# A change to a kernel

A Trainium2 kernel in Tile. Each change is traced through the code before it is run; then its result is given, and at the end why.

## The inputs

From the reference program:

~~~python
D_MODEL = 1024
BATCH = 1
SEQ = 512
DEPTH = 1
D_CONV = 512
CONV_K = 3
N_HEADS = 8
HEAD_DIM = 64
D_ATTN = N_HEADS * HEAD_DIM
N_IDX_HEADS = 8
IDX_DIM = 64
TOPK_MAX = 256
Q_BLOCK = 128
N_BUCKETS = 32
MAX_EXACT = 16
MAX_DISTANCE = 128
D_FF = -(-8 * D_MODEL // (3 * 256)) * 256
EPS = 1e-6
PROJ_SIZES = (
    D_CONV, D_CONV, D_CONV,
    D_ATTN, HEAD_DIM, HEAD_DIM,
    N_IDX_HEADS * IDX_DIM, IDX_DIM,
    N_IDX_HEADS,
    D_MODEL, D_MODEL,
)
N_PROJ = int(sum(PROJ_SIZES))
PROJ_SPLITS = [int(v) for v in np.cumsum(PROJ_SIZES)[:-1]]
QK_NOPE_DIM = 64
QK_ROPE_DIM = 32
V_HEAD_DIM = 64
Q_LORA_RANK = 384
KV_LORA_RANK = 256
ROPE_BASE = 10000.0
QK_DIM = QK_NOPE_DIM + QK_ROPE_DIM
ATTN_WIDTH = N_HEADS * V_HEAD_DIM
CONV_CHANNELS = 512
CONV_KERNEL = 31
N_GROUPS = 4
EXPERTS_PER_GROUP = 8
TOP_K_IN_GROUP = 2
D_EXPERT = 128
SPLIT_POINTS = tuple(int(v) for v in np.cumsum([Q_LORA_RANK, KV_LORA_RANK, QK_ROPE_DIM, 2 * CONV_CHANNELS]))
def setup_inputs(seed=0):
    out = dict(first_inputs(seed))
    for name, value in second_inputs(seed + 1).items():
        if name != "x":
            out[name + "_2"] = value
    return out
def setup_inputs(seed=0):
    import zlib
    import numpy as np
    out = dict(_drawn_inputs(seed))
    spreads = {}
    factors = {'b_gate': 8.0,
     'g_ffn': 3.578,
     'ada_b_2': 3.328,
     'norm1_g_2': 8.0,
     'norm2_g_2': 5.184,
     'q_norm_g_2': 8.0,
     'kv_norm_g_2': 8.0,
     'conv_b_2': 8.0,
     'conv_ln_g_2': 8.0,
     'conv_ln_b_2': 8.0,
     'router_group_b_2': 8.0,
     'router_expert_b_2': 7.902,
     'final_norm_g_2': 2.764}
    for name, (base, spread) in spreads.items():
        noise = np.random.default_rng([zlib.crc32(name.encode()), seed]).standard_normal(out[name].shape)
        drawn = base * np.exp(spread * noise) if base else spread * noise
        out[name] = __import__('jax').numpy.asarray(drawn.astype(out[name].dtype))
    for name, factor in factors.items():
        out[name] = (out[name] * factor).astype(out[name].dtype)
    return out
~~~

## The kernel

This version passes the check below. Parts that the changes do not touch are left out, as marked.

~~~python
import math
from contextlib import ExitStack
from itertools import chain
import numpy as np
import concourse.bass as bass
import concourse.tile as tile
from concourse import mybir
F32 = mybir.dt.float32
F32R = mybir.dt.float32r
I32 = mybir.dt.int32
ACT = mybir.ActivationFunctionType
ALU = mybir.AluOpType
AX = mybir.AxisListType
PSUM = bass.MemoryType.PSUM
P = 128
S = 512
D = 1024
NB = 4
DB = 8
EPS = 1e-6
NEG = -1e30
FB = 22
NG = 16 + 8
NL = 4
TAP = (0, 4, 6, 8, 8, 8, 8, 8)
LNK = 1
LNQ = 1
XD = 3
GK = 5
GQ = 4
UQ = {}
TAG = 6
GV = 3
LNG = ()
GCN = 11
GLA = (3, 0, 0, 0, 0, 0, 0, 0)
CO = (0, 0, 1, 1, 1, 1, 1, 1)
HIN = 1
PV1 = ()
PV2 = (0, 2)
NB_ = 33
NT_ = 7
NC_ = 35
HO2 = 1
HO1 = 0
NP2 = (0, 2)
HON = "ho"
STA = 1
GB1 = (1, 1, 1, 1, 1, 1, 1, 1, 0, 0)
NGA = 4
SC = (4, 4, 99, 4)
TOP = 3
GA1 = (0, 0, 0, 1, 0, 1, 0, 1, 1, 0)
NW = 9
NX = 9
NR = 12
NM = 7
NQ = 3
AHEAD = 2
FUR = 10
XQ = 2
FLY = 3
ADA = (0,0,0,0,0,0,4,4), 16
EXA = (0, 0, 3, 3)
EXP = (3, 0, 0, 3, 3, 3, 3, 0)
BF16 = mybir.dt.bfloat16
def tile_blocks(W, cols, K, mc):
    W = W[:, cols]
    M = W.shape[1] // P
    return np.ascontiguousarray(
        W.reshape(K, P, M // mc, mc, P).transpose(2, 1, 3, 0, 4))
def fcol(v):
    return np.ascontiguousarray(v.reshape(-1, P).T)
def rel_bucket_np(n):
    n = np.maximum(n, 0)
    large = 16 + (np.log(np.maximum(n, 1).astype(np.float32) / np.float32(16))
                  / np.float32(math.log(8)) * np.float32(16)).astype(np.int32)
    return np.where(n < 16, n, np.minimum(large, 31))
V1 = {}
_o = 0
for _n, _w in [("g_mix", 8), ("b_gate", 16), ("conv_w", 12), ("g_ffn", 8), ("g_final", 8)]:
    V1[_n] = _o
    _o += _w
NV1 = _o
V2 = {}
_o = 0
for _n, _w in [("norm1_g", 8), ("norm2_g", 8), ("q_norm_g", 3), ("kv_norm_g", 2), ("conv_w", 124),
               ("conv_b", 4), ("ln_g", 4), ("ln_b", 4), ("c", 8), ("ada_b", 48), ("g_fin", 8)]:
    V2[_n] = _o
    _o += _w
NV2 = _o
def arrays(i):
    a = {}
    cat = np.concatenate
    a["xT"] = np.ascontiguousarray(i["x"][0].T.reshape(DB, P, S).transpose(1, 0, 2))
    W = i["w_in"][0]
    r = np.arange
    idx = cat([r(2688, 2752), r(2688, 2752), r(2176, 2688), r(2048, 2112),
               r(2048, 2112), r(1536, 2048)])
    a["w_qk"] = tile_blocks(W, idx, DB, 1)
# ... lines 101 to 122 left out
    W = i["w_in_2"][0]
# ... lines 124 to 154 left out
    a["pos"] = np.ascontiguousarray(pos)
    a["posc"] = np.ascontiguousarray(pos.reshape(NB, P).T)
    cw = i["conv_w_2"][0]
    a["vec2"] = cat([fcol(i["norm1_g_2"][0]), fcol(i["norm2_g_2"][0]), fcol(i["q_norm_g_2"][0]),
                     fcol(i["kv_norm_g_2"][0]),
                     np.ascontiguousarray(cw.T.reshape(4, P, 31).transpose(1, 0, 2)).reshape(P, 124),
                     fcol(i["conv_b_2"][0]), fcol(i["conv_ln_g_2"][0]), fcol(i["conv_ln_b_2"][0]),
                     fcol(i["c_2"][0]), fcol(i["ada_b_2"][0]), fcol(i["final_norm_g_2"])], 1)
    cst = np.zeros((P, 896), np.float32)
    cst[:, :128] = np.eye(P)
    cst[:, 128:256] = 1.0 / D
    cst[:, 256:384] = r(P)[:, None] < r(P)[None, :]
    cst[:, 768:896] = np.where(r(P)[None, :] <= r(P)[:, None], 0.0, NEG)
    a["cst"] = cst
    mc = np.zeros((P, 264), np.float32)
    mc[:, 0:8] = 8.0 - r(8)
    mc[:, 8:40] = 128.0 * (r(32) // 16 * 8 + r(32) % 8) + 64.0 * (r(32) // 8 % 2)
    mc[:, 40:72] = 2048.0 - 64.0 - mc[:, 8:40]
    mc[:, 72:88] = r(16)
    mc[:, 88:112] = r(NG)
    mc[:, 112:240] = r(P)
    mc[:, 240:264] = np.stack([r(P)[:, None] + 0 * r(8), r(P)[:, None] * 0 + r(8) % NB, np.ones((P, 8))],
                              2).reshape(P, 24)
    a["moec"] = mc
    inv = (np.float32(10000.0) ** (-r(0, 32, 2, dtype=np.float32) / np.float32(32))).astype(np.float32)
    rc = np.zeros((P, 4), np.float32)
    rc[64:, 0] = np.tile(inv, 4)
    rc[64:96, 1] = 0.25
    rc[64:96, 2] = np.float32(math.pi / 2)
    rc[64:, 3] = 1.0
    rc[96:112, 3] = -1.0
    a["rc"] = rc
    oh = np.zeros((32, 640), np.float32)
    d = 511 - r(640)
    oh[rel_bucket_np(d), r(640)] = 1.0
    a["oh"] = oh
    return a
def build(tc, A, out, taps=None):
    nc = tc.nc
    ctx = ExitStack()
    E = ctx.enter_context
    kpool = E(tc.tile_pool(name="kp", bufs=1))
    dram = E(tc.tile_pool(name="dr", bufs=1, space=bass.MemoryType.DRAM))
    wpool = E(tc.tile_pool(name="w", bufs=1))
    psp = E(tc.tile_pool(name="ps", bufs=1, space=PSUM))
    lpool_cm = tc.tile_pool(name="l", bufs=1, side="right")
    lpool = lpool_cm.__enter__()
    epool_cm = tc.tile_pool(name="e", bufs=1)
    epool = epool_cm.__enter__()
    V, G = nc.vector, nc.gpsimd
    TT, STT, TS = V.tensor_tensor, V.scalar_tensor_tensor, V.tensor_scalar
    act = nc.scalar.activation
    mm = nc.tensor.matmul
    keep = tc.keep_in_program_order
    BUFS = {"b": NB_, "t": NT_, "c": NC_}
    LATE = {"h", "x", "ah", "v", "cc", "m2"}
    EARLY = {"xg", "q", "sc", "mk", "cv", "e", "p", "mA", "hid", "rt", "yc", "lat", "qn", "kn", "kp", "k", "u", "qa", "ka", "q2", "cm", "vv", "im", "ho"}
    late = []
    def blk(name, dt=F32):
        if late:
            return late[0].tile([P, S], dt, tag="t", bufs=3, name=name)
        pool, tag = (lpool, "b") if name in LATE else (epool, "c") if name in EARLY else (lpool, "t")
        return pool.tile([P, S], dt, tag=tag, bufs=BUFS[tag], name=name)
    def psum(tag, name=None):
        return psp.tile([P, S], F32, tag=tag, bufs={"mm": 3, "lg": 2, "tp": 2, "po": 1}[tag],
                        name="p" + (name or tag))
    def raw_tile(name="raw", dt=F32):
        return wpool.tile([P, D], dt, tag="w", bufs=NW, name=name)
    def f(t):
        return t.bitcast(F32)
    def const(name, shape, dt=F32, src=None):
        t = kpool.tile(list(shape), dt, name=name)
        nc.sync.dma_start(t, A[name] if src is None else src)
        return t
    vec = const("vec1", (P, NV1))
    cst = kpool.tile([P, 384], F32, name="cst")
    ident, ones = cst[:, 0:128], cst[:, 128:256]
    one1 = kpool.tile([P, P], F32, name="one1")
    G.memset(one1, 1.0)
    def vcol(n, j, w=1):
        o = V1[n] + j
        return vec[:, o:o + w]
    def vcol2(n, j, w=1):
        o = V2[n] + j
        return vec2[:, o:o + w]
    def split(v, hi, lo, scale=None, eng=None):
        if scale is None:
            act(hi, v, ACT.Copy)
            (eng or V).tensor_tensor(lo, v, f(hi), ALU.subtract)
        else:
            act(hi, v, ACT.Copy, scale=scale)
            STT(lo, v, scale, f(hi), ALU.mult, ALU.subtract)
    def pair_of(name):
        return blk(name, F32R), blk(name, F32R)
    def spill(t):
        d = dram.tile([P, S], F32, name="spill%d" % len(spills))
        spills.append(d)
        nc.sync.dma_start(d, t)
        return d
    spills = []
    def fetch(d, name):
        t = blk(name)
        nc.sync.dma_start(t, d)
        return t
    def wload(src, n):
        raw = raw_tile()
        nc.sync.dma_start(raw[:, :n], src)
        return raw
    def wsplit(raw, n, eng=None):
        wh, wl = raw_tile("wh", F32R), raw_tile("wl", F32R)
        act(wh[:, :n], raw[:, :n], ACT.Copy)
        (eng or G).tensor_tensor(wl[:, :n], raw[:, :n], f(wh[:, :n]), ALU.subtract)
        return wh, wl
    def mm3(ps, wh, wl, o, K, xs, M=P, first=True, last=True):
        n = 3 * K
        j = 0
        for w, i in ((wh, 0), (wh, 1), (wl, 0)):
            for k in range(K):
                mm(ps, w[:, o + k * M:o + (k + 1) * M], xs[k][i],
                   start=(first and j == 0), stop=(last and j == n - 1))
                j += 1
    def dense(name, K, xs, evac, src=None, m0=0, lead=0, eng=None, raws=None,
              loaded=None):
        src = A[name] if src is None else src
        C, _, mc = src.shape[:3]
        c0 = lead // mc
        if lead:
            ws, pss = [], []
            for c in range(c0):
                raw = raws[c] if raws else wload(src[c].rearrange("p m k c -> p (m k c)"), mc * K * P)
                if loaded:
                    loaded(c, raw)
                w = wsplit(raw, mc * K * P, eng)
                for j in range(mc):
                    ws.append((*w, j * K * P))
                    pss.append(psum("mm", name))
            yield
            for k in range(K):
                for (wh, wl, o), ps in zip(ws, pss):
                    o += k * P
                    mm(ps, wh[:, o:o + P], xs[k][0], start=(k == 0), stop=False)
                    mm(ps, wh[:, o:o + P], xs[k][1], start=False, stop=False)
                    mm(ps, wl[:, o:o + P], xs[k][0], start=False, stop=(k == K - 1))
            yield
            for m, ps in enumerate(pss):
                evac(m0 + m, ps)
                yield
        for c in range(c0, C):
            w = src[c].rearrange("p m k c -> p (m k c)")
            if K <= DB:
                raw = wload(w, mc * K * P)
                if loaded:
                    loaded(c, raw)
                wh, wl = wsplit(raw, mc * K * P)
                for j in range(mc):
                    ps = psum("mm", name)
                    mm3(ps, wh, wl, j * K * P, K, xs)
                    evac(m0 + c * mc + j, ps)
                    yield
            else:
                ps = psum("mm", name)
                for k0, k1 in ((0, 6), (6, K)):
                    n = (k1 - k0) * P
                    wh, wl = wsplit(wload(w[:, k0 * P:k1 * P], n), n)
                    mm3(ps, wh, wl, 0, k1 - k0, xs[k0:k1], first=(k0 == 0), last=(k1 == K))
                evac(m0 + c, ps)
                yield
    def go(g, between=None):
        for i, _ in enumerate(g):
            if between:
                between(i)
    def rsqrt4(v, new, out=None):
        u, y = new(), new()
        TS(y.bitcast(I32), v.bitcast(I32), -0.5, float(0x5F3759DF), ALU.mult, ALU.add)
        for n in range(3):
            TT(u, v, y, ALU.mult)
            STT(u, u, -0.5, y, ALU.mult, ALU.mult)
            STT(y if n < 2 or out is None else out, u, 1.5, y, ALU.add, ALU.mult)
        return y if out is None else out
    def four(name="r4"):
        return kpool.tile([P, NB], F32, tag="r4", bufs=12, name=name)
    def spread(r4, out=None):
        dg = blk("s")
        ps = psum("tp", "spread")
        for b in range(NB):
            o = slice(b * P, (b + 1) * P)
            TS(dg[:, o], ident, r4[:, b:b + 1], None, ALU.mult)
            mm(ps[:, o], one1, dg[:, o])
        out = blk("s") if out is None else out
        act(out, ps, ACT.Copy)
        return out
    def rstd_of(ms, scale=1.0, out=None):
        a = four()
        TS(a, ms[:, :NB], scale, EPS, ALU.mult, ALU.add)
        return spread(rsqrt4(a, four), out)
    class Ssq:
        def __init__(self, eng=None):
            self.acc, self.eng = None, eng or V
        def add(self, t, scale=1.0):
            if self.acc is None:
                self.acc = blk("acc")
                act(self.acc, t, ACT.Square, scale=scale)
            else:
                sq = blk("sq")
                act(sq, t, ACT.Square, scale=scale)
                self.eng.tensor_tensor(self.acc, self.acc, sq, ALU.add)
        def done(self, *more):
            ps = psum("tp", "ssq")
            ts = self.acc, *more
            for b in range(NB):
                for i, t in enumerate(ts):
                    mm(ps[:, b:b + 1], t[:, b * P:(b + 1) * P], ones[:, 0:1], start=(i == 0),
                       stop=(i == len(ts) - 1), skip_group_check=True)
            return ps
    x = [blk("x") for _ in range(DB)]
    first = []
    for k in range(DB):
        nc.sync.dma_start(x[k], A["xT"][:, k])
        if k in (0, 2, 4):
            first.append(wload(A["w_qk"][k // 2].rearrange("p m k c -> p (m k c)"), D))
    nc.sync.dma_start(cst[:, :256], A["cst"][:, :256])
    nc.sync.dma_start(cst[:, 256:], A["cst"][:, 256:384])
    cmask = blk("cm")
    nc.sync.dma_start(cmask, A["cst"][:, 384:])
    xg = []
    for k in range(DB):
        a = pair_of("xg")
        split(x[k], *a, scale=vcol("g_mix", k))
        xg.append(a)
    ik, kk, iqs, qs = [], [], [], []
    NDEF = 5
    g = dense("w_qk", DB, xg, lambda m, ps: ev_qk(m, ps), src=A["w_qk"][0:NDEF], lead=3, eng=V, raws=first)
    next(g)
    ssq = Ssq(G)
    for k in range(DB):
        ssq.add(x[k])
    r = rstd_of(ssq.done())
    next(g)
    h = []
    def norm_h():
        for k in range(DB):
            t = blk("t")
            STT(t, x[k], vcol("g_mix", k), r, ALU.mult, ALU.mult)
            a = pair_of("h")
            split(t, *a, eng=G if k % 2 else V)
            h.append(a)
    def ev_qk(m, ps):
        if m < NDEF:
            t = blk("t")
            TT(t, ps, r, ALU.mult)
            ps = t
        if m in (0, 5):
            s = 1.0 if m == 0 else -0.125
            a = pair_of("q")
            (ik if m == 0 else kk).append(a)
            split(ps, *a, scale=s)
            return
        for j in range(2):
# ... lines 413 to 422 left out
    ps = psum("mm", "vi")
# ... lines 424 to 426 left out
    ps = psum("tp")
# ... lines 428 to 430 left out
    iw = kpool.tile([P, NB, 8], F32, name="iw")
# ... lines 432 to 435 left out
    def score(b, i):
        W = (b + 1) * P
        if i == 0:
            sc[b] = blk("sc")
        acc = sc[b][:, :W]
        ps = psum("lg", "score")
        lq = iqs[i][:, b * P:(b + 1) * P]
        mm(ps[:, :W], lq, ik[0][0][:, :W], start=True, stop=False)
        mm(ps[:, :W], lq, ik[0][1][:, :W], start=False, stop=True)
        rl = blk("rl")
        act(rl[:, :W], ps[:, :W], ACT.Relu)
        STT(acc, rl[:, :W], iw[:, b, i:i + 1], cmask[:, S - W:] if i == 0 else acc, ALU.mult, ALU.add)
    def topk(b, j):
        W = (b + 1) * P
        acc = sc[b][:, :W]
        m8 = kpool.tile([P, 8], F32, name="m8", tag="m8", bufs=2)
        keep(V.max(m8, acc))
        keep(V.match_replace(acc, m8, acc, -3e38))
        if j == 15:
            mk[b] = blk("mk")[:, :W]
            TS(mk[b], acc, -2e38, -NEG, ALU.is_gt, ALU.mult)
    class Tasks:
        def __init__(self, *ts):
            self.ts = list(ts)
        def run(self, n):
            for fn, *a in self.ts[:n]:
                fn(*a)
            del self.ts[:n]
# ... lines 464 to 469 left out
    TS(mk[0], cmask[:, 384:], -1.0, None, ALU.mult)
    oh, bs = raw_tile("oh")[:32, :640], raw_tile("bs")[:8, :640]
    nc.sync.dma_start(oh, A["oh"])
    rel = const("rel", (32, 8))
    bd = dram.tile([8, 640], F32, name="bd")
    for o, n in ((0, 512), (512, 128)):
        ps = psum("tp")
        mm(ps[:8, :n], rel, oh[:, o:o + n])
        TS(bs[:, o:o + n], ps[:8, :n], -1.0, None, ALU.mult)
    nc.sync.dma_start(bd, bs)
    bt = dram.tile([8, P, S], F32, name="bt")
    nc.sync.dma_start(bt, bass.AP(tensor=bd.tensor, offset=bd.offset + 127,
                                    ap=[[640, 8], [-1, P], [1, S]]))
    vec2 = const("vec2", (P, NV2))
# ... lines 484 to 488 left out
    adac = kpool.tile([P, 48], F32, name="adac")
    cpad = kpool.tile([P, DB, 32], F32, name="cpad")
    G.memset(cpad, 0.0)
    act(cpad[:, :, 0], vec2[:, V2["c"]:V2["c"] + 8], ACT.Silu)
    trib = kpool.tile([P, P], BF16, name="trib")
    oneb = kpool.tile([P, P], BF16, name="oneb")
    G.tensor_copy(trib, cst[:, 256:384])
    tri2 = kpool.tile([32, 64], BF16, name="tri2")
    G.tensor_copy(tri2[:, :32], cst[:32, 256:288])
    G.tensor_tensor(tri2[:, 32:], cst[:32, 256:288], cst[:32, :32], ALU.add)
    moeb = kpool.tile([P, 176], BF16, name="moeb")
# ... lines 500 to 523 left out
    def beside(i):
        scores.run(SC[3])
        if not scores.ts:
            tops.run(TOP)
    go(dense("w_cv", DB, h, ev_cv), beside)
    gts = {}
    def ev_ga(m, ps):
        t = blk("g")
        act(t, ps, ACT.Sigmoid, bias=vcol("b_gate", m))
        gts[m] = t
    mA = []
    def ev_ya(m, ps):
        t = blk("mA")
        TT(t, ps, gts[m], ALU.mult)
        mA.append(t)
    ga, ya = dense("w_ga", DB, h, ev_ga), dense("w_ya", 4, chl, ev_ya)
    for _ in range(NGA):
# ... lines 541 to 546 left out
    def ev_gs(m0, bias, now=0):
        def ev(m, ps):
            t = blk("g")
            act(t, ps, ACT.Sigmoid if m < now else ACT.Identity, bias=bias(m0 + m))
            gd[m0 + m] = spill(t), m < now
        return ev
    def gate(m):
        d, done = gd[m]
        g = fetch(d, "g")
        if not done:
            act(g, g, ACT.Sigmoid)
        return g
    gb = dense("w_gb", DB, h, ev_gs(8, lambda m: vcol("b_gate", m)))
    def ada(c):
        ps = psum("lg", "ada")
# ... lines 562 to 574 left out
    mx, sm, ri = (kpool.tile([P, 8, NB], F32, name=n) for n in ("mx", "sm", "ri"))
    ex, pos_ = {}, {}
    def softmax(h_, b):
        e, r = ex[h_][b], ri[:, h_, b:b + 1]
        act(e, e, ACT.Exp, scale=-1.0, bias=mx[:, h_, b:b + 1], accum_out=sm[:, h_, b:b + 1])
        V.reciprocal(r, sm[:, h_, b:b + 1])
        (G if b in NP else V).tensor_scalar(e, e, r, None, ALU.mult)
    NP = ()
    def head_out(j, po, hi, lo, c=0):
        a, b = slice(64 * j, 64 * j + 64), slice(64 - 64 * j, 128 - 64 * j)
        t = blk(HON)
        act(t[a, c:], po[b, c:], ACT.Copy)
        TT(t[a, c:], po[a, c:], t[a, c:], ALU.add)
        if c:
            act(t[a, :c], po[a, :c], ACT.Copy)
        act(hi[a], t[a], ACT.Copy)
        HO.tensor_tensor(lo[a], t[a], f(hi[a]), ALU.subtract)
    HO = G if HO1 else V
    def copy(v, a, b):
        if v:
            V.tensor_copy(a, b)
        else:
            act(a, b, ACT.Copy)
    strips = {}
    def logits1(h_, b):
        if b == 0:
            for i in range(h_ if h_ else 0, min(h_ + STA, 8)):
                if i not in strips:
                    strips[i] = blk("st")
                    nc.sync.dma_start(strips[i], bt[i])
            e0, e1, e2 = blk("e"), blk("e"), blk("e")
            ex[h_] = [e0[:, 384:], e1[:, :256], e0[:, :384], e2]
        W = (b + 1) * P
        ps = psum("lg")
# ... lines 609 to 612 left out
        G.tensor_tensor(e, strips[h_][:, S - W:], mk[b], ALU.add)
        V.tensor_tensor_reduce(e, ps[:, :W], e, 1.0, 3e38, ALU.add, ALU.min, mx[:, h_, b:b + 1])
    ahl = []
    def values1(h_, s):
        if s == 0:
            if h_ % 2 == 0:
                ahl.append(pair_of("ah"))
            pos_[h_] = psum("po")
        e, po = ex[h_], pos_[h_]
# ... lines 622 to 624 left out
        pts[s] = blk("p")
        o = s * P
        copy(s in PV1, pts[s][:, o:], pt[:, o:])
        if s < 2:
            return
        j = h_ % 2
        a, b = po[64 * j:64 * j + 64], po[64 - 64 * j:128 - 64 * j]
        for d, c in V1S[s]:
            mm((a, b)[d][:, c * P:], vi_[:, c], pts[c][:, c * P:], start=(c < 2), stop=(c > 1),
               skip_group_check=True)
        if s == NB - 1:
            head_out(j, po, *ahl[h_ // 2], P)
            ex.pop(h_)
    pts = {}
    V1S = {2: ((0, 0), (1, 1)), 3: ((1, 2), (0, 3))}
    for h_ in range(8 + 2):
        for b in range(NB):
            if h_ >= 2:
                values1(h_ - 2, b)
            if 1 <= h_ < 9:
                softmax(h_ - 1, b)
            if h_ < 8:
                logits1(h_, b)
        for _ in range(GB1[h_]):
            next(gb, None)
        if h_ >= 2:
            adas.run(ADA[0][h_ - 2])
        for _ in range(GA1[h_]):
            next(ga, None)
            next(ya, None)
    go(gb)
    for _ in range(DB):
        next(ga, None)
        next(ya, None)
    mg = []
    def ev_yb(m, ps):
        t = gate(8 + m)
        TT(t, ps, t, ALU.mult)
        G.tensor_tensor(t, t, mA[m], ALU.add)
        a = pair_of("h")
        split(t, *a)
        mg.append(a)
    go(dense("w_yb", 4, ahl, ev_yb, lead=2))
    x = [fetch(A["xT"][:, k], "x") for k in range(DB)]
    ssq = Ssq()
    h = []
    def ev_o(m, ps):
        TT(x[m], ps, x[m], ALU.add)
        ssq.add(x[m])
        a = pair_of("xg")
        split(x[m], *a, scale=vcol("g_ffn", m))
        h.append(a)
    go(dense("w_o1", DB, mg, ev_o, lead=3))
    C1 = 6.28125
    C2 = 4059 * 2.0 ** -21
    C3 = 2 * math.pi - C1 - C2
    MAG = 1.5 * 2.0 ** 23
    def rope_tables():
        rt = blk("rt")
        ang, kk, q = blk("t"), blk("t"), slice(64, P)
        posb = blk("posb", I32)
        nc.sync.dma_start(posb, A["pos"].broadcast_to([P, S]))
        V.tensor_copy(rt[q], posb[q])
        TS(ang[q], rt[q], rc[q, 0:1], None, ALU.mult)
        TS(kk[q], ang[q], 1 / (2 * math.pi), rc[q, 1:2], ALU.mult, ALU.add)
        TS(kk[q], kk[q], MAG, MAG, ALU.add, ALU.subtract)
        for cc in (C1, C2, C3):
            STT(ang[q], kk[q], -cc, ang[q], ALU.mult, ALU.add)
        TS(ang[q], ang[q], rc[q, 2:3], 3.1415925, ALU.add, ALU.min)
        TS(ang[q], ang[q], -3.1415925, None, ALU.max)
        act(rt[q], ang[q], ACT.Sin)
        TS(rt[q], rt[q], rc[q, 3:4], None, ALU.mult)
        return rt
    def masks():
        posb = blk("posb", I32)
        nc.sync.dma_start(posb, A["pos"].broadcast_to([P, S]))
        def parts(src, n):
            o = []
            for s, op in ((12, ALU.arith_shift_right), (4095, ALU.bitwise_and)):
                t = blk("t", I32)[:, :n]
                TS(t, src, s, None, op)
                u = blk("t")[:, :n]
                V.tensor_copy(u, t)
                o.append(u)
            return o
        kh_, kl_ = parts(posb, S)
        qh_, ql_ = parts(posc, NB)
# ... lines 712 to 721 left out
    gs1 = kpool.tile([P, 8], F32, name="gs1")
# ... lines 723 to 725 left out
    for half in range(2):
        hid = []
        st = {}
        def ev_gu(m, ps):
            t = blk("t")
            if m % 2 == 0:
                TT(t, ps, r, ALU.mult)
                act(t, t, ACT.Silu)
                G.tensor_tensor(t, t, r, ALU.mult)
                st["g"] = t
            else:
                TT(t, ps, st["g"], ALU.mult)
                a = pair_of("h" if len(hid) < 9 else "hid")
                split(t, *a)
                hid.append(a)
        if half == 0:
            r = rstd_of(ssq.done(), out=blk("m2"))
        go(dense("w_gu", DB, h, ev_gu, src=A["w_gu"][half * 22:(half + 1) * 22]),
           lambda i: i % 6 == 4 and 24 - len(adas.ts) < ADA[1] and adas.run(1))
        def ev_d(m, ps):
            TT(x[m], ps, x[m], ALU.add)
            if half:
                a = pair_of("xg")
                split(x[m], *a, scale=gs1[:, m:m + 1])
                xg.append(a)
                s1.add(x[m])
                s2.add(x[m], scale=vcol("g_final", m))
# ... lines 753 to 758 left out
    KQ = 96
# ... lines 760 to 765 left out
    def rope(ps, d):
        b = blk("t")
        TT(d[lo_], ps[lo_], rt[lo_], ALU.mult)
        TT(b[lo_], ps[hi_], rt[hi_], ALU.mult)
        G.tensor_tensor(d[lo_], d[lo_], b[lo_], ALU.add)
# ... lines 771 to 784 left out
    def lat_norm(first, n, g, o, neg):
        r = rstd_of(ssl[first].done(), D / (n * P))
        g = vcol2(g, 0, n)
        if neg:
            TS(g, g, -sc_, None, ALU.mult)
        for j in range(n):
            t = lat[first + j]
            STT(t, t, g[:, j:j + 1], r, ALU.mult, ALU.mult)
            o.append(pair_of("qn" if neg else "kn"))
            split(t, *o[j])
    pc = psum("lg", "shift")
    shc = kpool.tile([P, NL], F32, name="shc")
    shr = blk("rt")
    def shift(c, raw):
        o = slice(c * P, (c + 1) * P)
        for k in range(DB):
            mm(pc[:1, o], adac[:, k:k + 1], raw[:, k * P:(k + 1) * P], start=(k == 0), stop=(k == DB - 1))
        act(shr[:1, o], pc[:1, o], ACT.Copy)
        if c >= NL - 2:
            ps = psum("lg", "shift")
            for j in range(0 if c < NL - 1 else c, c + 1):
                mm(ps[:, j:j + 1], shr[:1, j * P:(j + 1) * P], one1[:1, :1])
                act(shc[:, j:j + 1], ps[:, j:j + 1], ACT.Copy)
    g = dense("w_lat", DB, xg, ev_lat, src=A["w_lat"][0:NL], lead=3, loaded=shift)
    next(g)
    ps1, ps2 = s1.done(), s2.done()
    t = four()
    TS(t, ps1[:, :NB], EPS, EPS * EPS, ALU.mult, ALU.add)
    TT(t, ps2[:, :NB], t, ALU.add)
    r12 = spread(rsqrt4(t, four))
    h = []
    for k in range(DB):
        t = blk("t")
        STT(t, x[k], gs1[:, k:k + 1], r12, ALU.mult, ALU.mult)
        a, b = pair_of("h")
        act(a, t, ACT.Identity, bias=adac[:, k:k + 1])
        STT(b, t, adac[:, k:k + 1], f(a), ALU.add, ALU.subtract)
        h.append((a, b))
    go(g)
    go(dense("w_lat", DB, h, ev_lat, src=A["w_lat"][NL:], m0=NL))
    yc = []
    cs = {}
    taps31 = Tasks()
    def tap31(y, u, j, k):
        s = 30 - k
        w = vcol2("conv_w", 31 * j + k)
        if s == 0:
            keep(TS(y, u, w, vcol2("conv_b", j), ALU.mult, ALU.add))
        else:
            keep(STT(y[:, s:], u[:, :S - s], w, y[:, s:], ALU.mult, ALU.add))
    def ev_cv2(m, ps):
        j, w = divmod(m, 2)
        if w == 0:
            cs["s"] = blk("t")
            act(cs["s"], ps, ACT.Sigmoid)
            return
        u, y = blk("u"), blk("yc")
        TT(u, ps, cs["s"], ALU.mult)
        yc.append(y)
        taps31.ts += [(tap31, y, u, j, k) for k in range(30, -1, -1)]
    xd = []
    def beside(i):
        taps31.run(TAP[i])
        if i == LNK:
            lat_norm(3, 2, "kv_norm_g", kn, False)
        if i == LNQ:
            lat_norm(0, 3, "q_norm_g", qn, True)
        if i == XD:
            r1 = rstd_of(ps1)
            for k in range(DB):
                STT(x[k], x[k], vcol("g_final", k), r1, ALU.mult, ALU.mult)
                xd.append(spill(x[k]))
    go(dense("w_cv2", DB, h, ev_cv2), beside)
    def values_in():
        wh, wl = wsplit(wload(A["w_uv"].rearrange("p k c -> p (k c)"), 1024), 1024)
        for b in range(NB):
            ps = psum("mm", "v")
            n = 0
            for i, w in ((0, wh), (1, wh), (0, wl)):
                for k in range(2):
                    mm(ps, kn[k][i][:, b * P:(b + 1) * P], w[:, k * S:(k + 1) * S],
                       start=(n == 0), stop=(n == 5))
                    n += 1
            vh.append(blk("v"))
            act(vh[b], ps, ACT.Copy)
    vh = []
    qa, ka, ks, qq = [], [], {}, {}
    def ev_q(m, ps):
        t = blk("qa")
        act(t[:64], ps[:64], ACT.Copy)
        rope(ps, t)
        qa.append(t)
    def keys():
        wk = wsplit(wload(A["w_uk"][0].rearrange("p m k c -> p (m k c)"), 1024), 1024)
        for i in range(4):
            ps = psum("mm", "k")
            mm3(ps, *wk, i * 2 * P, 2, kn)
            for j in range(2):
                t = blk("ka")
                act(t[:64], ps[64 * j:64 * j + 64], ACT.Copy)
                G.tensor_copy(t[lo_], kp[0][lo_])
                ka.append(t)
    def head_in(h_):
        for n, t, d in (("k", ka[h_], ks), ("q2", qa[h_], qq)):
            d[h_] = pair_of(n)
            act(d[h_][0][:KQ], t[:KQ], ACT.Copy)
            G.tensor_tensor(d[h_][1][:KQ], t[:KQ], f(d[h_][0][:KQ]), ALU.subtract)
    def logits2(h_, b):
        q, k = qq[h_], ks[h_]
        ps = psum("lg")
        for n, (qi, ki) in enumerate(((0, 0), (0, 1), (1, 0))):
            mm(ps, q[qi][:KQ, b * P:(b + 1) * P], k[ki][:KQ], start=(n == 0), stop=(n == 2))
        e = blk("e")
        V.tensor_tensor_reduce(e, ps, mk[b], 1.0, 3e38, ALU.add, ALU.min, mx[:, h_, b:b + 1])
        ex.setdefault(h_, []).append(e)
    def values2(h_, s):
        if s == 0:
            if h_ % 2 == 0:
                ahl.append(pair_of("ah"))
            pos_[h_] = psum("po")
        e, po = ex[h_], pos_[h_]
# ... lines 906 to 913 left out
        if s == NB - 1:
            head_out(h_ % 2, po, *ahl[h_ // 2])
            ex.pop(h_)
    cc = []
    def conv_norm():
        sy = blk("t")
# ... lines 920 to 922 left out
        ps = psum("tp", "ln")
# ... lines 924 to 929 left out
        for j in range(4):
            (G if j in LNG else V).tensor_tensor(yc[j], yc[j], r, ALU.mult)
            act(yc[j], yc[j], ACT.Silu, scale=vcol2("ln_g", j), bias=vcol2("ln_b", j))
            a = pair_of("cc")
            split(yc[j], *a, eng=G if j in LNG else V)
            cc.append(a)
    uq = dense("w_uq", 3, qn, ev_q)
    gates = chain(dense("w_gb2", DB, h, ev_gs(8, lambda m: 0.0, DB)), dense("w_ga2", DB, h, ev_gs(0, lambda m: 0.0, DB - sum(GLA))))
# ... lines 938 to 944 left out
        for _ in range(UQ.get(i, i >= GQ)):
# ... lines 946 to 952 left out
    def ev_co(m, ps):
        t = blk("m2")
        TT(t, ps, gate(8 + m), ALU.mult)
        mA.append(t)
    co = dense("w_co", 4, cc, ev_co)
    ahl = []
    NP, HO = NP2, (G if HO2 else V)
# ... lines 960 to 965 left out
                softmax(h_ - 1, b)
            if h_ < 8:
                logits2(h_, b)
            if h_ < 7 and b == HIN:
                head_in(h_ + 1)
        if h_ >= 2:
            for _ in range(GLA[h_ - 2]):
                next(gates)
            for _ in range(CO[h_ - 2]):
                next(co)
    go(gates)
    go(co)
    def ev_oa(m, ps):
        g = gate(m)
        TT(g, ps, g, ALU.mult)
        G.tensor_tensor(g, g, mA[m], ALU.add)
        a = mgp.tile([P, S], F32R, tag="mg", bufs=16, name="mg"), mgp.tile([P, S], F32R, tag="mg", bufs=16, name="mg")
        split(g, *a)
        mg.append(a)
    epool_cm.__exit__(None, None, None)
    mx = E(tc.tile_pool(name="mx", bufs=1, reuse_waits="tile"))
    mgp_cm = tc.tile_pool(name="mg", bufs=1, reuse_waits="tile")
    mgp = mgp_cm.__enter__()
    adas.run(99)
    gs2 = kpool.tile([P, 8], F32, name="gs2")
    STT(gs2, adac[:, 32:40], 1.0, vcol2("norm2_g", 0, 8), ALU.add, ALU.mult)
    def row(c, out):
        for q in range(2):
            dg = blk("s")
            pt = psum("lg", "row")
            for k in range(4):
                o = slice(k * P, (k + 1) * P)
                TS(dg[:, o], ident, c[:, 4 * q + k:4 * q + k + 1], None, ALU.mult)
                mm(pt[:, o], one1, dg[:, o])
            act(out[:, q * S:(q + 1) * S], pt, ACT.Copy)
    pb = psum("lg", "rb")
    for k in range(DB):
        t = blk("t")[:, :P]
        TS(t, one1, adac[:, 24 + k:25 + k], None, ALU.mult)
        mm(pb[:, :36], t, wr[:, k], start=(k == 0), stop=(k == DB - 1))
    rb = kpool.tile([P, 36], F32, name="rb")
    TT(rb, pb[:, :36], br, ALU.add)
    TT(wr, wr, gs2.unsqueeze(2).to_broadcast([P, DB, 36]), ALU.mult)
    def x_tile(name):
        return mx.tile([P, D], F32, tag="x", bufs=2, name=name)
    x = {}
    def fetch_x(m):
        if m < DB:
            t = x_tile("x")
            for j in range(2):
                x[m + j] = t[:, j * S:(j + 1) * S]
                nc.sync.dma_start(x[m + j], xd[m + j])
    ml, mr = [], []
    loads = []
    order = [e + j for b in (0, 16) for e in range(b, b + 8) for j in (0, 8)]
    THIRDS = [(n, j) for n in range(30) for j in range(3)] + [(30, 0), (30, 1), (31, 0), (31, 1), (30, 2), (31, 2)]
    we = {}
    nt = [0]
    def third():
        i = nt[0] % (NX + NR + NW + NM)
        nt[0] += 1
        if i < NX:
            return mx.tile([P, D], F32, tag="we", bufs=NX, name="we")
        if i < NX + NR:
            return mr[0].tile([P, D], F32, tag="we", bufs=NR, name="we")
        if i < NX + NR + NW:
            return raw_tile("we")
        return ml[0].tile([P, D], F32, tag="we", bufs=NM, name="we")
    def load(src, j, after=False):
        w = third()
        d = keep(nc.sync.dma_start(w, src[:, j * D:(j + 1) * D]))
        if after:
            tc.add_manual_dep(d.ins, loads[-FLY].ins.name, mybir.DependencyInfo(
                mybir.DependencyClass.Sync, mybir.DependencyReason.DATA), reason="loads in flight")
        loads.append(d)
        return w
    def more(n, after=False):
        for _ in range(n):
            e, j = THIRDS[len(we)]
            we[e, j] = load(A["we"][order[e]], j, after)
    def loaded(c, raw):
        if c == 1:
            fetch_x(0)
            fetch_x(2)
        more(EXA[c])
    go(dense("w_oa", 4, ahl, ev_oa, lead=2, loaded=loaded))
    lpool_cm.__exit__(None, None, None)
    mr.append(E(tc.tile_pool(name="mr", bufs=1, side="right", reuse_waits="tile")))
    late.append(mr[0])
    xp_cm = tc.tile_pool(name="xp", bufs=1, reuse_waits="tile")
    xp = xp_cm.__enter__()
    htok = dram.tile([S, D], F32, name="htok")
    acc = dram.tile([S, D], F32, name="acc")
    ssq = Ssq()
    x3t = [xp.tile([P, D], F32, tag="x3t", bufs=NB, name="x3t") for _ in range(NB)]
    gt2r = mr[0].tile([P, D], F32, name="gt2r")
    row(adac[:, 40:48], gt2r)
    pr = psum("po", "router")
    lgf, pss = [], []
    def ev_o2(m, ps):
        if m in (2, 4):
            fetch_x(m + 2)
        if m == DB - 1:
            lgf.append(x_tile("lgf"))
            act(lgf[0][:36, :S], pr[0:36], ACT.Copy)
        STT(x[m], ps, adac[:, 16 + m:17 + m], x[m], ALU.mult, ALU.add)
        if m < DB - 1:
            ssq.add(x[m])
        else:
            sq = blk("sq")
            act(sq, x[m], ACT.Square)
            pss.append(ssq.done(sq))
        o = 64 * (m % 2)
        mm(pr[o:o + 36], wr[:, m], x[m], start=(m < 2), stop=(m >= 6))
        pt = psum("lg", "x3t")
        for b in range(NB):
            nc.tensor.transpose(pt[:, b * P:(b + 1) * P], x[m][:, b * P:(b + 1) * P], ident)
        for b in range(NB):
            o = slice(b * P, (b + 1) * P)
            act(x3t[b][:, m * P:(m + 1) * P], pt[:, o], ACT.Copy)
        if m % XQ == XQ - 1:
            o = slice((m + 1 - XQ) * P, (m + 1) * P)
            for d in (htok, acc):
                for b in range(NB):
                    nc.sync.dma_start(d[b * P:(b + 1) * P, o], x3t[b][:, o])
    o2 = dense("w_o2", DB, mg, ev_o2, lead=3, loaded=lambda c, raw: more(EXP[c]))
    next(o2)
    go(o2)
    xp_cm.__exit__(None, None, None)
    mgp_cm.__exit__(None, None, None)
    ml.append(E(tc.tile_pool(name="ml", bufs=1, reuse_waits="tile")))
    slots = dram.tile([NG * P, 4], F32, name="slots")
    a = four()
    TS(a, pss[0][:, :NB], 1.0, EPS, ALU.mult, ALU.add)
    r4 = rsqrt4(a, four)
    lgs = lgf[0][:36, S:]
    TT(lgs, pr[64:100], lgf[0][:36, :S], ALU.add)
    pl = psum("tp", "logits")
    for b in range(NB):
        nc.tensor.transpose(pl[:, b * 36:(b + 1) * 36], lgs[:, b * P:(b + 1) * P], ident[:36, :36])
    more(NX + NR + NW - len(we))
    small = {"new": lambda: ml[0].tile([P, D], F32, tag="q", bufs=NQ, name="q")}
    late_, last_ = {"new": lambda: x_tile("col")}, {"new": lambda: x_tile("cmp")}
    def sm_(*shape, dt=F32, of=small):
        n = int(np.prod(shape)) // (2 if dt == BF16 else 1)
        if "t" not in of or of["o"] + n > D:
            of["t"], of["o"] = of["new"](), 0
        o = of["o"]
        of["o"] = o + n
        t = of["t"][:, o:o + n]
        if dt != F32:
            t = t.bitcast(dt)
        return t if len(shape) == 1 else t.rearrange(
            "p (a b) -> p a b" if len(shape) == 2 else "p (a b c) -> p a b c" if len(shape) == 3
            else "p (a b c d) -> p a b c d", **dict(zip("abcd"[1:len(shape)], shape[1:])))
# ... lines 1121 to 1123 left out
    def bc(t, n):
        return t.unsqueeze(len(t.shape)).to_broadcast(list(t.shape) + [n])
    def first_max(v, n, prio):
        m, oh_, c = sm_(NB), sm_(NB, n), sm_(NB)
        V.tensor_reduce(m, v, AX.X, ALU.max)
        TT(oh_, v, bc(m, n), ALU.is_equal)
        TT(oh_, oh_, prio.unsqueeze(1).to_broadcast([P, NB, n]), ALU.mult)
        V.tensor_reduce(c, oh_, AX.X, ALU.max)
        TT(oh_, oh_, bc(c, n), ALU.is_equal)
        return m, oh_
    gm, og = first_max(rl[:, :, 0:4], 4, moec[:, 4:8])
    ge, gv, d = (kpool.tile([P, *n], F32, name=c) for c, n in (("ge", [NB, 4]), ("gv", [NB]), ("dw", [NB])))
# ... lines 1136 to 1160 left out
    nx = kpool.tile([32, P], BF16, name="nx")
# ... lines 1162 to 1168 left out
    def eb(t):
        return t.unsqueeze(1).to_broadcast([P, NB, 32])
# ... lines 1171 to 1195 left out
    slt = kpool.tile([P, NG, 4], F32, name="slt")
    sidx = kpool.tile([P, NG, 2], I32, name="sidx")
# ... lines 1198 to 1232 left out
    ei = kpool.tile([P, 17], I32, name="ei")
    def further_tiles():
        ci = sm_(33, of=last_)
        V.tensor_copy(ci[:, :32], cx[:, 32:64])
        t = sm_(16, 32, dt=BF16, of=last_)
        TT(t, ci[:, :32].unsqueeze(1).to_broadcast([P, 16, 32]), bc(moec[:, 72:88], 32), ALU.is_le)
        ef = sm_(16, of=last_)
        V.tensor_reduce(ef, t, AX.X, ALU.add)
        TS(ef, ef, 31.0, None, ALU.min)
        V.tensor_copy(ei[:, 0:16], ef)
        TS(ci[:, 32:33], ci[:, 31:32], 1.0, None, ALU.max)
        V.tensor_copy(ei[:, 16:17], ci[:, 32:33])
    def gather(si_, n=P):
        xg = ml[0].tile([P, D], F32, tag="q", bufs=NQ, name="xg")
        nc.gpsimd.indirect_dma_start(
            out=xg[:n], out_offset=None, in_=htok,
            in_offset=bass.IndirectOffsetOnAxis(ap=si_[:n, 0:1], axis=0))
        return xg
    def hidden(ws, xg, st):
        n = 64 * len(ws)
        for q in range(2):
            o = slice(q * S, (q + 1) * S)
            act(xg[:n, o], xg[:n, o], ACT.Copy, scale=st[:n, 3:4])
        xt = x_tile("xt").rearrange("p (k t) -> p k t", k=DB)
        for q in range(2):
            pt = psum("tp")
            for j in range(4):
                k, o = 4 * q + j, slice(j * P, j * P + n)
                nc.tensor.transpose(pt[:, o], xg[:n, k * P:(k + 1) * P], ident[:n, :n])
                if j % 2:
                    act(xt[:, k, :n], pt[:, o], ACT.Identity, scale=gs2[:, k:k + 1], bias=adac[:, 24 + k:25 + k])
                else:
                    TS(xt[:, k, :n], pt[:, o], gs2[:, k:k + 1], adac[:, 24 + k:25 + k], ALU.mult, ALU.add)
        pg = psum("lg")
        for k in range(DB):
            for j, w in enumerate(ws):
                mm(pg[64 * j:64 * j + 64, :256], xt[:, k, 64 * j:64 * j + 64],
                   w[k // 4][:, k % 4 * 256:(k % 4 + 1) * 256], start=(k == 0), stop=(k == DB - 1))
        hs = mr[0].tile([P, 2, P], F32, tag="hs", bufs=2, name="hs")
        act(hs[:n, 0], pg[:n, 0:128], ACT.Silu)
        STT(hs[:n, 1], pg[:n, 128:256], st[:n, 2:3], hs[:n, 0], ALU.mult, ALU.mult)
        return hs
    def down(ws, hs, y):
        n = 64 * len(ws)
        pt = psum("tp")
        nc.tensor.transpose(pt[:, :n], hs[:n, 1], ident[:n, :n])
        ht = mr[0].tile([P, P], F32, tag="ht", bufs=2, name="ht")
        V.tensor_copy(ht[:, :n], pt[:, :n])
        for q in range(2):
            py = psum("mm")
            for j, w in enumerate(ws):
                mm(py[64 * j:64 * j + 64], ht[:, 64 * j:64 * j + 64], w[2][:, q * S:(q + 1) * S])
            TT(y[:n, q * S:(q + 1) * S], py[:n], gt2r[:n, q * S:(q + 1) * S], ALU.mult)
    def add(ws, hs, dst):
        n = 64 * len(ws)
        y = ml[0].tile([P, D], F32, tag="y", bufs=2, name="y")
        down(ws, hs, y)
        nc.gpsimd.indirect_dma_start(
            out=acc, out_offset=bass.IndirectOffsetOnAxis(ap=dst[:n], axis=0),
            in_=y[:n], in_offset=None, bounds_check=S - 1, oob_is_err=False, compute_op=ALU.add)
    def further(t):
        ev = nc.sync.value_load(ei[0:1, bass.ds(t, 1)], min_val=0, max_val=31)
        src = A["we"][bass.ds(ev, 1)].rearrange("o p n -> p (o n)")
        return [[load(src, j) for j in range(3)]]
    seq = list(range(FUR)) + [16] + list(range(FUR, 16))
    xgs, hss, wes = {}, {}, {}
    def weights(i):
        g = seq[i]
        if g == 16:
            wes[i] = further(0)
            return
        more(6 * g + 6 - len(we), True)
        wes[i] = [[we[n, j] for j in range(3)] for n in (2 * g, 2 * g + 1)]
    def fetch_rows(g):
        return gather(sidx[:, g], 64 if g == 16 else P)
    for i in range(AHEAD):
        xgs[i] = fetch_rows(seq[i])
    rest_of_slots()
    further_tiles()
    more(NM, True)
    for i in range(17):
        if i + AHEAD < 17:
            xgs[i + AHEAD] = fetch_rows(seq[i + AHEAD])
        if i == 12:
            keep(nc.sync.dma_start(slots[16 * P:].rearrange("(g p) c -> p g c", p=P), slt[:, 16:]))
        weights(i)
        hss[i] = hidden(wes[i], xgs.pop(i), slt[:, seq[i]])
        if i:
            add(wes.pop(i - 1), hss.pop(i - 1), sidx[:, seq[i - 1], 1:2])
    oh = x_tile("oh").bitcast(F32R)[:, :S].rearrange("p (b t) -> p b t", b=NB)
    for b in range(NB):
        TS(oh[:, b], it128, float(P * b), slt[:, seq[16], 1:2], ALU.add, ALU.is_equal)
    gfr = ml[0].tile([P, D], F32, tag="q", bufs=NQ, name="gfr")
    row(vcol2("g_fin", 0, 8), gfr)
    ntl = nc.values_load(ei[0:1, 16:17], min_val=1, max_val=16)
    with tc.For_i(1, ntl) as t:
        st = mr[0].tile([P, 4], F32, name="lsl")
        nc.sync.dma_start(st[:64], slots[bass.ds(16 * P + 64 * t, 64)])
        ix = mr[0].tile([P, 2], I32, name="lix")
        V.tensor_copy(ix[:64], st[:64, 0:2])
        w = further(t)
        add(w, hidden(w, gather(ix, 64), st), ix[:, 1:2])
    fin = []
    for b in range(NB):
        fin.append(raw_tile("fin"))
        (nc.scalar if b % 2 else nc.sync).dma_start(fin[b], acc[b * P:(b + 1) * P])
    y, yh, yl = x_tile("y"), raw_tile("yh", F32R), raw_tile("yl", F32R)
    down(wes[16], hss[16], y)
    for q in range(2):
        o = slice(q * S, (q + 1) * S)
        split(y[:, o], yh[:, o], yl[:, o])
    for b in range(0, NB, 2):
        ms = mr[0].tile([P, 2], F32, tag="ms", bufs=2, name="ms")
        for j in range(2):
            t = fin[b + j]
            for q in range(2):
                o = slice(q * S, (q + 1) * S)
                ps = psum("mm")
                mm(ps, oh[:, b + j], yh[:, o], start=True, stop=False)
                mm(ps, oh[:, b + j], yl[:, o], start=False, stop=True)
                TT(t[:, o], ps, t[:, o], ALU.add)
            act(ml[0].tile([P, D], F32, tag="y", bufs=2, name="sq"), t, ACT.Square, accum_out=ms[:, j:j + 1])
        TS(ms, ms, 1.0 / D, EPS, ALU.mult, ALU.add)
        r = rsqrt4(ms, lambda: mr[0].tile([P, 2], F32, tag="rs1", bufs=4, name="rs1"))
        for j in range(2):
            t = fin[b + j]
            STT(t, t, r[:, j:j + 1], gfr, ALU.mult, ALU.mult)
            (nc.scalar if j else nc.sync).dma_start(out[(b + j) * P:(b + j + 1) * P], t)
    ctx.close()
def kernel(**inputs):
    import concourse.bacc as bacc
    from concourse.bass_utils import run_bass_kernel_spmd
    nc = bacc.Bacc("TRN2", target_bir_lowering=False, num_devices=1)
    arrs = arrays({n: np.asarray(v) for n, v in inputs.items()})
    args = {n: nc.dram_tensor("in_" + n, a.shape, mybir.dt.from_np(a.dtype), kind="ExternalInput").ap()
            for n, a in arrs.items()}
    out = nc.dram_tensor("out_0", (S, D), F32, kind="ExternalOutput").ap()
    with tile.TileContext(nc, schedule_with_timeline_sim=True) as tc:
        build(tc, args, out)
    r = run_bass_kernel_spmd(nc, [{"in_" + n: a for n, a in arrs.items()}], core_ids=[0])
    return r.results[0]["out_0"].reshape(1, S, D)
~~~

## The check

Each version is built for the chip and then run in the instruction-level simulator with its race detector on. The run must end, and the outputs must be finite and agree with the reference within bounds. A version can fail by a data race, a semaphore race, a deadlock, NaN or inf, wrong values, a read of memory that it has not written, or a refusal by the build. The simulator fills memory that was never written with NaN and refuses most reads of bytes that still belong to an earlier tile. Tile gives a tile its slot at its first write; tiles of one tag take their slots in the order in which the code first writes them, while other ready work may be reordered; a deadlock over slots is found when the kernel is built. The race detector takes semaphore waits and drains, with what follows from them, as order. Queue order serves between TensorE's matmuls and transposes, except in the row-tile case below; on another engine it does not order a compute instruction's write after an earlier compute instruction's read, whatever the distance. It also counts as data races, when nothing orders them, two engines on one PSUM bank and 32-partition quadrant, reads included; two matmuls from different row tiles of one tiling mode into one bank and quadrant; and two Pool instructions in which different Q7 cores both read or both write the same 16 partitions, the cores being counted from each operand's start partition. A wait on an engine's compute instruction covers its earlier compute instructions. Most reads of SBUF or PSUM bytes last written under another tensor's name are refused, padding included.

## Change 1, to the kernel above

~~~diff
--- before.py
+++ after.py
@@ -38,9 +38,9 @@
 HIN = 1
 PV1 = ()
 PV2 = (0, 2)
-NB_ = 33
+NB_ = 28
 NT_ = 7
-NC_ = 35
+NC_ = 32
 HO2 = 1
 HO1 = 0
 NP2 = (0, 2)
@@ -54,7 +54,7 @@
 NW = 9
 NX = 9
 NR = 12
-NM = 7
+NM = 9
 NQ = 3
 AHEAD = 2
 FUR = 10
@@ -195,6 +195,7 @@
     E = ctx.enter_context
     kpool = E(tc.tile_pool(name="kp", bufs=1))
     dram = E(tc.tile_pool(name="dr", bufs=1, space=bass.MemoryType.DRAM))
+    xpool = E(tc.tile_pool(name="x", bufs=1, reuse_waits="tile"))
     wpool = E(tc.tile_pool(name="w", bufs=1))
     psp = E(tc.tile_pool(name="ps", bufs=1, space=PSUM))
     lpool_cm = tc.tile_pool(name="l", bufs=1, side="right")
@@ -207,7 +208,7 @@
     mm = nc.tensor.matmul
     keep = tc.keep_in_program_order
     BUFS = {"b": NB_, "t": NT_, "c": NC_}
-    LATE = {"h", "x", "ah", "v", "cc", "m2"}
+    LATE = {"h", "ah", "v", "cc", "m2"}
     EARLY = {"xg", "q", "sc", "mk", "cv", "e", "p", "mA", "hid", "rt", "yc", "lat", "qn", "kn", "kp", "k", "u", "qa", "ka", "q2", "cm", "vv", "im", "ho"}
     late = []
     def blk(name, dt=F32):
@@ -366,7 +367,12 @@
                     mm(ps[:, b:b + 1], t[:, b * P:(b + 1) * P], ones[:, 0:1], start=(i == 0),
                        stop=(i == len(ts) - 1), skip_group_check=True)
             return ps
-    x = [blk("x") for _ in range(DB)]
+    def x_tile(name):
+        return xpool.tile([P, D], F32, tag="x", bufs=4, name=name)
+    x = []
+    for k in range(DB // 2):
+        t = x_tile("x")
+        x += [t[:, :S], t[:, S:]]
     first = []
     for k in range(DB):
         nc.sync.dma_start(x[k], A["xT"][:, k])
@@ -665,7 +671,6 @@
         split(t, *a)
         mg.append(a)
     go(dense("w_yb", 4, ahl, ev_yb, lead=2))
-    x = [fetch(A["xT"][:, k], "x") for k in range(DB)]
     ssq = Ssq()
     h = []
     def ev_o(m, ps):
@@ -842,7 +847,6 @@
         TT(u, ps, cs["s"], ALU.mult)
         yc.append(y)
         taps31.ts += [(tap31, y, u, j, k) for k in range(30, -1, -1)]
-    xd = []
     def beside(i):
         taps31.run(TAP[i])
         if i == LNK:
@@ -853,7 +857,6 @@
             r1 = rstd_of(ps1)
             for k in range(DB):
                 STT(x[k], x[k], vcol("g_final", k), r1, ALU.mult, ALU.mult)
-                xd.append(spill(x[k]))
     go(dense("w_cv2", DB, h, ev_cv2), beside)
     def values_in():
         wh, wl = wsplit(wload(A["w_uv"].rearrange("p k c -> p (k c)"), 1024), 1024)
@@ -1006,15 +1009,6 @@
     rb = kpool.tile([P, 36], F32, name="rb")
     TT(rb, pb[:, :36], br, ALU.add)
     TT(wr, wr, gs2.unsqueeze(2).to_broadcast([P, DB, 36]), ALU.mult)
-    def x_tile(name):
-        return mx.tile([P, D], F32, tag="x", bufs=2, name=name)
-    x = {}
-    def fetch_x(m):
-        if m < DB:
-            t = x_tile("x")
-            for j in range(2):
-                x[m + j] = t[:, j * S:(j + 1) * S]
-                nc.sync.dma_start(x[m + j], xd[m + j])
     ml, mr = [], []
     loads = []
     order = [e + j for b in (0, 16) for e in range(b, b + 8) for j in (0, 8)]
@@ -1044,9 +1038,6 @@
             e, j = THIRDS[len(we)]
             we[e, j] = load(A["we"][order[e]], j, after)
     def loaded(c, raw):
-        if c == 1:
-            fetch_x(0)
-            fetch_x(2)
         more(EXA[c])
     go(dense("w_oa", 4, ahl, ev_oa, lead=2, loaded=loaded))
     lpool_cm.__exit__(None, None, None)
@@ -1063,8 +1054,6 @@
     pr = psum("po", "router")
     lgf, pss = [], []
     def ev_o2(m, ps):
-        if m in (2, 4):
-            fetch_x(m + 2)
         if m == DB - 1:
             lgf.append(x_tile("lgf"))
             act(lgf[0][:36, :S], pr[0:36], ACT.Copy)
@@ -1285,7 +1274,7 @@
             TT(y[:n, q * S:(q + 1) * S], py[:n], gt2r[:n, q * S:(q + 1) * S], ALU.mult)
     def add(ws, hs, dst):
         n = 64 * len(ws)
-        y = ml[0].tile([P, D], F32, tag="y", bufs=2, name="y")
+        y = x_tile("y")
         down(ws, hs, y)
         nc.gpsimd.indirect_dma_start(
             out=acc, out_offset=bass.IndirectOffsetOnAxis(ap=dst[:n], axis=0),
@@ -1319,7 +1308,7 @@
         hss[i] = hidden(wes[i], xgs.pop(i), slt[:, seq[i]])
         if i:
             add(wes.pop(i - 1), hss.pop(i - 1), sidx[:, seq[i - 1], 1:2])
-    oh = x_tile("oh").bitcast(F32R)[:, :S].rearrange("p (b t) -> p b t", b=NB)
+    oh = blk("oh", F32R).rearrange("p (b t) -> p b t", b=NB)
     for b in range(NB):
         TS(oh[:, b], it128, float(P * b), slt[:, seq[16], 1:2], ALU.add, ALU.is_equal)
     gfr = ml[0].tile([P, D], F32, tag="q", bufs=NQ, name="gfr")
@@ -1351,7 +1340,7 @@
                 mm(ps, oh[:, b + j], yh[:, o], start=True, stop=False)
                 mm(ps, oh[:, b + j], yl[:, o], start=False, stop=True)
                 TT(t[:, o], ps, t[:, o], ALU.add)
-            act(ml[0].tile([P, D], F32, tag="y", bufs=2, name="sq"), t, ACT.Square, accum_out=ms[:, j:j + 1])
+            act(x_tile("sq"), t, ACT.Square, accum_out=ms[:, j:j + 1])
         TS(ms, ms, 1.0 / D, EPS, ALU.mult, ALU.add)
         r = rsqrt4(ms, lambda: mr[0].tile([P, 2], F32, tag="rs1", bufs=4, name="rs1"))
         for j in range(2):
~~~

### Trace

**1. The hunks.**
- Constants: `NB_` 33→28 (tag "b", 2 KiB blocks, pool l), `NC_` 35→32 (tag "c", pool e), `NM` 7→9 (4 KiB "we" tiles in ml).
- New left pool `xpool` between `dram` and `wpool`, `reuse_waits="tile"`.
- "x" leaves `LATE`.
- `x_tile` moves up: [P, D], tag "x", bufs 4. `x` becomes eight half-tile views of four tiles.
- `x = [fetch(A["xT"]...)]` goes, and so do `xd` and its spills.
- The mx `x_tile` (bufs 2), `x = {}`, `fetch_x` and its calls in `loaded` and `ev_o2` go.
- `add`'s `y` and the final `sq` move from ml tag "y" to `x_tile`.
- `oh` moves to `blk("oh", F32R)`, which is mr tag "t", bufs 3.

**2. Value of x up to the first residual.** Does anything printed write `x[k]` between the load and `ev_o`? `split(x[k], *a, ...)` writes `a`; `ssq.add(x[k])` writes acc and sq; `norm_h` writes `t`. None writes x. `TT(x[m], ps, x[m], ALU.add)` in `ev_o` therefore still adds the input. The removed fetch read the same bytes that the tiles hold.

**3. Value of x through the second block.** `ev_d` adds in place. `h` is built from `x[k]` before `go(dense("w_cv2"...))`. The `XD` step then runs `STT(x[k], x[k], vcol("g_final", k), r1, ...)`, later in program order than the h reads, and Tile records that WAR. Earlier this value went through `xd`; now `STT(x[m], ps, adac[...], x[m], ...)` in `ev_o2` reads it in SBUF. No printed line writes x in between. Shapes stay [P, S], and list indexing replaces the dict.

**4. The fifth "x" tile.** At m = 7 `lgf` is first written by `act(lgf[0][:36, :S], pr[0:36], ...)`. Four slots hold x pairs (0,1), (2,3), (4,5), (6,7), so lgf takes pair (0,1). Its last readers are the square, `mm(pr...)` and the transposes at m = 0 and 1, none of which needs lgf. x[6] and x[7] remain in the fourth slot until m = 7 ends. Reads of lgf stay in `[:36]`, halves `:S` and `S:`, both written first by `act` and `TT(lgs, ...)`.

**5. Later "x" tiles.** "col" and "cmp" take further slots and serve slot tables computed before the expert loop. Then come xt(0), xt(1), y(0), xt(2), y(1), and so on. At trip i, xt(i) dies with the gate matmuls of `hidden`. y(i-1) dies with its scatter-add. xt(i+1) does not need y(i) written, so no cycle arises. The middle trip i = 10 handles g = 16 with n = 64: `y[:n]` is written and `in_=y[:n]` read. At i = 16, xt(16) and then y(15) are the last before the loop. In `For_i` one xt and one y are live, with four slots and no older tile alive.

**6. Tail.** Could `split(y[:, o], ...)` read rows that `down` leaves unwritten? `seq[16]` is 15, so `wes[16]` has two experts, n = 128 and all rows are written. `sq` is written whole and never read. `y` and four `sq` fit rotation over four slots.

**7. `oh` in mr.** Its slot is live across `For_i`. `row` afterwards takes two `blk("s")` tiles, and 1 + 2 fits three. The loop body uses xt, hs, ht, y, lsl and lix among others, but no `blk`. The tile is [P, 512] F32R, rearranged to 4×128. `TS` writes all four parts before `mm(ps, oh[:, b + j], yh...)` reads them; both operands are F32R as before.

**8. Tag "b" at 28.** First block: h 16 + ah 8 = 24. `w_yb`: ah 8 + mg 16 = 24. `ev_gu`: 9 pairs + m2 = 19. Second attention after h has gone: v 4 + cc 8 + ah 8 + m2 8 = 28, exactly full. While h is alive: 16 + 4 + cc 8 = 28, and ah would need two more at h_ = 2. Is that a cycle? The last h readers are `next(gates)` by `GLA[0] = 3`, after `head_out` in code. They need tags "w", "mm" and "t", not "b" and not ah. Tile may issue them while ah waits, so h is freed. Where `conv_norm` is called is left out.

**9. Tag "c" at 32.** A tight printed place is the second attention at h_ = 2. After b = 2: qa and ka of heads 4..7 are 8, q2/k pairs of heads 2 and 3 are 8, mk 2, and e is 4 + 4 + 3 = 11. That is 29. At b = 3 two "p" make 31, and they go before `ho` takes a place; then head 0's four e tiles are free. This fits if yc has gone and `values2` holds two p at a time; both depend on omitted lines. In `w_gu`: xg 16 + hid 4 = 20.

**10. Space, by phase, without kp.** First phase, before: w 36 + e 70 + l 80 = 186 KiB; after: x 16 + 36 + 64 + 70 = 186. After e closes, before: w 36 + mx 44 + mg 32 + l 80 = 192; after: 16 + 36 + 36 + 32 + 70 = 190. After l closes, mr is 49152 + 6144 + 4096 + 2048 + 1024 + about 256 = 62720 bytes. Left side before: 36 + 44 + 32 + 16 = 128 KiB; now 16 + 36 + 36 + 32 + 16 = 136 KiB = 139264 bytes. The sum is 201984. ml is 36 + 12 = 48 KiB, equal to mg + xp, so the last phase is the same.

**11. kp in bytes.** Printed: vec1 224, cst 1536, one1 512, r4 384, iw 128, m8 64, rel 32, vec2 896, adac 192, cpad 1024, trib and oneb 512, tri2 128, moeb 352, mx/sm/ri 384, gs1/shc/gs2 96, rb 160, ge/gv/dw 128, nx 256, slt 384, sidx 192, ei 96. That gives 7680. The loads wr 1152, br 160, rc and posc 64, and moec 1056 are not printed; if all are in kp it is 10112. Total 212096 against about 212,800, leaving about 700 bytes. The Trainium skill's SBUF page gives about 208 KiB usable after the descriptor scratch. Unseen kp tiles could exceed the margin, so the full total cannot be formed.

**12. `NM` = 9.** `third()` cycles over 9 + 12 + 9 + 9 = 39 tiles. `more(NM, True)` follows `more(NX + NR + NW - len(we))`, so the first 30 come from mx, mr and raw tiles and the next nine from ml. `loads[-FLY]` exists by then. 39 < 96 thirds. Each tag's tiles take slots in the order of their first writes.

**13. Weighing.** The values, ordering and first writes all close. The riskiest new access is lgf over x[0] and x[1], closed by their last reads at m = 0 and 1. What remains is capacity: "b" comes out exactly at its new bound and "c" near its own, and SBUF sits within about a KiB. A refusal for space would be met first, then a slot deadlock. The printed lines show neither, so a pass is forecast with a real reservation on space.

Verdict before the run: it passes the check (chance of passing: 66 in 100).

### Result

The version passed the check.

## Why change 1 passed

A near version deadlocked:

~~~text
DeadlockException: Deadlock detected!
Tile x_3044 (needed by I-3045, InstDMACopy from kernel.py::258) is waiting for a slot of tag 't' of pool 'l' (bufs=7); all of that tag's slots are held by x_3030, x_3032, x_3034, x_3036, x_3038, x_3040, x_3042.
Tile pw_gu_3467 (needed by I-3468, InstMatmult from kernel.py::274) is waiting for a slot of tag 'mm' of pool 'ps' (bufs=3); all of that tag's slots are held by pw_gu_3395, pw_gu_3430, pw_o1_3324.
Tile wh_3535 (needed by I-3537, InstActivation from kernel.py::266) is waiting for a slot of tag 'w' of pool 'w' (bufs=9); all of that tag's slots are held by raw_3533, wh_3391, wh_3426, wh_3463, wh_3498, wl_3392, wl_3427, wl_3464, wl_3499.
[cut]
~~~

From that version to this one:

~~~diff
--- before.py
+++ after.py
@@ -672,5 +672,4 @@
         mg.append(a)
     go(dense("w_yb", 4, ahl, ev_yb, lead=2))
-    x = [fetch(A["xT"][:, k], "x") for k in range(DB)]
     ssq = Ssq()
     h = []
~~~

`x` now lives in four `xpool` tiles, and it can live there only because the reload `x = [fetch(A["xT"][:, k], "x") for k in range(DB)]` is gone. `fetch` calls `blk(name)`. With "x" no longer in `LATE` and never in `EARLY`, `blk` sends it to pool `l`, tag "t", which has `NT_ = 7` slots.

The near version keeps that line and asks for eight such tiles. Its message says so: `x_3044`, needed by an `InstDMACopy`, waits for tag 't' of pool 'l' (bufs=7), whose slots are held by `x_3030` to `x_3042`, seven tiles. None can be freed early, since each is read again in `ev_o`, `ev_d`, at `XD` and in `ev_o2`. The eighth never gets a slot. Every later "t" tile queues behind it, such as those of `ev_gu`, so the "mm" and "w" waits in the message likely follow from this.

Without the line, `TT(x[m], ps, x[m], ALU.add)` uses the tiles loaded at the start. No printed line before it writes them, so they still hold the input. The deciding rule, from the code and the message: a tag cannot hold more live tiles than its `bufs`. Tile finds this while building, so the near version has no program to reach a chip.

The trace in hindsight. The forecast was right. Step 2 decided it on values: the reload fetched bytes that the tiles still held. No step asked where a kept `fetch(..., "x")` would land, so the tag "t" deadlock was not seen. The recount confirms 28 blocks of "b", and 212096 of about 212,800 bytes with the unprinted constants assumed. The pass settles the doubts over space and over slot cycles. Step 8 rested partly on the omitted call of `conv_norm`, step 9 on the omitted body of `values2`, and step 11 on a guess at unprinted `kp` tiles.

To carry over. When a name is taken out of a table that chooses a tile's pool and tag, look for every remaining allocation under that name, see which tag it falls into, and count its live tiles against that tag's `bufs`.
